# A change to a kernel

A Trainium2 kernel in Tile. Each change is traced through the code before it is run; then its result is given, and at the end why.

## The inputs

From the reference program:

~~~python
D_MODEL = 1024
BATCH = 1
SEQ = 256
DEPTH = 2
GRID_W = 64
CTX_LEN = 256
HEAD_DIM = 64
N_MIXERS = 4
GROUP_W = D_MODEL // N_MIXERS
HEADS = GROUP_W // HEAD_DIM
KV_HEADS_A = HEADS // 2
KV_HEADS_D = HEADS // 2
DIFF_DIM = HEAD_DIM // 2
WINDOW = 128
BLOCK_Q = 128
NA_ROWS = 8
NA_COLS = 16
ROPE_BASE = 10000.0
N_EXPERTS = 16
N_EXPERT_GROUPS = 4
EXPERTS_PER_GROUP = N_EXPERTS // N_EXPERT_GROUPS
TOP_K = 2
D_EXPERT = D_MODEL // 2
MOE_BLOCK = 256
ADA_CHUNKS = 6
EPS = 1e-6
NEG = -1e30
F32 = jnp.float32
COL_SIZES = (HEADS * HEAD_DIM, KV_HEADS_A * HEAD_DIM, KV_HEADS_A * HEAD_DIM,
             HEADS * HEAD_DIM, HEADS * HEAD_DIM, HEADS * HEAD_DIM,
             HEADS * 2 * DIFF_DIM, HEADS * 2 * DIFF_DIM, HEADS * HEAD_DIM,
             HEADS * HEAD_DIM, KV_HEADS_D * HEAD_DIM, KV_HEADS_D * HEAD_DIM)
D_IN = sum(COL_SIZES)
kernel_name = "hybrid_headgroup_diffusion_moe_trunk"
_drawn_inputs = setup_inputs
def setup_inputs(seed: int = 0) -> dict:
    key = jax.random.key(seed)
    ks = jax.random.split(key, 23)
    D = D_MODEL
    def nrm(k, shape, s):
        return jax.random.normal(k, shape, jnp.float32) * s
    def gain(k, shape):
        return 1.0 + 0.02 * jax.random.normal(k, shape, jnp.float32)
    return {
        "x": nrm(ks[0], (BATCH, SEQ, D), 1.0),
        "c": nrm(ks[1], (BATCH, D), 1.0),
        "ctx": nrm(ks[2], (BATCH, CTX_LEN, D), 1.0),
        "c_ctx": nrm(ks[3], (D,), 1.0),
        "ada_w": nrm(ks[4], (DEPTH, D, ADA_CHUNKS * D), 0.25 * D ** -0.5),
        "ada_b": nrm(ks[5], (DEPTH, ADA_CHUNKS * D), 0.02),
        "norm_mix_g": gain(ks[6], (DEPTH, D)),
        "norm_ffn_g": gain(ks[7], (DEPTH, D)),
        "w_in": nrm(ks[8], (DEPTH, D, D_IN), D ** -0.5),
        "qk_g_win": gain(ks[9], (DEPTH, 2, HEAD_DIM)),
        "qk_g_na": gain(ks[10], (DEPTH, 2, HEAD_DIM)),
        "qk_g_diff": gain(ks[11], (DEPTH, 2, DIFF_DIM)),
        "qk_g_gqa": gain(ks[12], (DEPTH, 2, HEAD_DIM)),
        "sink_win": nrm(ks[13], (DEPTH, HEADS), 0.5),
        "rpb_na": nrm(ks[14], (DEPTH, HEADS, 2 * NA_ROWS - 1, 2 * NA_COLS - 1), 0.1),
        "lambda_diff": nrm(ks[15], (DEPTH, 4, DIFF_DIM), 0.1),
        "out_gain": gain(ks[16], (DEPTH, D)),
        "w_out": nrm(ks[17], (DEPTH, D, D), D ** -0.5),
        "router_w": nrm(ks[18], (D, N_EXPERTS), D ** -0.5),
        "router_b": nrm(ks[19], (N_EXPERTS,), 0.01),
        "w_gate": nrm(ks[20], (DEPTH, N_EXPERTS, D, D_EXPERT), D ** -0.5),
        "w_up": nrm(ks[21], (DEPTH, N_EXPERTS, D, D_EXPERT), D ** -0.5),
        "w_down": nrm(ks[22], (DEPTH, N_EXPERTS, D_EXPERT, D), D_EXPERT ** -0.5),
    }
def setup_inputs(seed=0):
    import zlib
    import numpy as np
    out = dict(_drawn_inputs(seed))
    spreads = {}
    factors = {'norm_mix_g': 5.553,
     'norm_ffn_g': 3.436,
     'qk_g_win': 8.0,
     'qk_g_na': 8.0,
     'qk_g_diff': 8.0,
     'qk_g_gqa': 8.0,
     'sink_win': 8.0,
     'rpb_na': 6.792,
     'lambda_diff': 4.655,
     'out_gain': 8.0}
    for name, (base, spread) in spreads.items():
        noise = np.random.default_rng([zlib.crc32(name.encode()), seed]).standard_normal(out[name].shape)
        drawn = base * np.exp(spread * noise) if base else spread * noise
        out[name] = __import__('jax').numpy.asarray(drawn.astype(out[name].dtype))
    for name, factor in factors.items():
        out[name] = (out[name] * factor).astype(out[name].dtype)
    return out
~~~

## The kernel

This version passes the check below. Parts that the changes do not touch are left out, as marked.

~~~python
import math
from contextlib import ExitStack, nullcontext
import numpy as np
import concourse.bass as bass
import concourse.tile as tile
from concourse import mybir
from concourse.ap import dram_disjoint_views
from concourse.masks import make_identity
F32 = mybir.dt.float32
F32R = mybir.dt.float32r
F16 = mybir.dt.float16
BF16 = mybir.dt.bfloat16
I32 = mybir.dt.int32
AF = mybir.ActivationFunctionType
OP = mybir.AluOpType
AX = mybir.AxisListType
D = 1024
L = 2
# ... lines 19 to 21 left out
NE = 16
# ... lines 23 to 27 left out
NC = (0, 5)
ND = 1
NB = ((4, 5, 7, 3, 6, 8, 2, 1, 0), (1, 3, 4, 0, 5, 2, 6, 7, 8))
PK = dict(c=(0, 16), nmg=(16, 16), og=(32, 16), rw=(48, 128), nfg=(176, 16), ab=(192, 16))
PKN = 208
RW = dict(g=(0, 2 * 448), sink=(896, 8), rb=(904, 16), lam=(920, 256))
RWN = 1176
CN = dict(rope=(0, 2 * 192), bm=(384, 64))
# ... lines 36 to 42 stand in the diff
    nc = tc.nc
    ctx = ExitStack()
    V, S, G, PE = nc.vector, nc.scalar, nc.gpsimd, nc.tensor
    def pool(name, bufs=1, space=None, stack=None, side=None):
        kw = {} if space is None else dict(space=space)
        if side is not None:
# ... lines 49 to 56 left out
    def psum(tag):
        return ps.tile([128, 512], F32, name=tag, bufs=dict(mm=2, ada=1, tr=2, S=2, o=1)[tag])
    def pinned(ins):
        tc.keep_in_program_order(ins)
    def prefer(l, *by):
        return tc.high_priority(by[l])
    rots = dict()
    def psum_x(tag, l, n):
        if l == 0:
            return psum(tag)
        rots[tag] = rots.get(tag, 0) + 1
        return psum("ada" if rots[tag] % n == 0 else tag)
    jobs = []
# ... lines 70 to 76 stand in the diff
        rings[tag] = pl
        for i in range(len(order)):
            pl.tile([128, 2048], F32, name=f"w{tag}{i}", bufs=1)
        slots_free.extend((tag, i) for i in order)
        pump()
    def add_tile(tag, t):
        fixed[tag, 0] = t
        slots_free.append((tag, 0))
        pump()
    def slot(x):
        return fixed[x] if x in fixed else rings[x[0]].tile([128, 2048], F32, name=f"w{x[0]}{x[1]}", bufs=1)
    def drop_ring(tag):
        assert all(x[0] != tag for x in used)
        slots_free[:] = [x for x in slots_free if x[0] != tag]
    def stream(out, in_):
        with tc.issue_after(state["dma"]) if state["dma"] is not None else nullcontext():
            state["dma"] = nc.sync.dma_start(out, in_).ins
# ... lines 94 to 100 stand in the diff
            slots_free.remove(x)
            t = slot(x)
            tv = t.rearrange("p (k n) -> p k n", n=view)
            stream(tv, src.rearrange("(k p) n -> p k n", p=128))
            issued.append((nm, x, tv))
            state["emit"] += 1
# ... lines 107 to 114 stand in the diff
        for _ in range(n):
            slots_free.append(used.pop(0))
        pump()
    ada_q = []
    def jobs_ada(n):
        for _ in range(n):
            l, cg, k = ada_q.pop(0)
            jobs.append((f"ada{l}{cg}", 2048, a["ada_w"][l, 128 * k:128 * k + 128, 2048 * cg:2048 * cg + 2048]))
    for l in range(L):
# ... lines 124 to 127 left out
    order = [nm for g in GROUPS for nm in CHUNKS[g]]
    def job_in(l, nm):
        jobs.append((f"in{l}{nm}", 256, a["w_in"][l, :, CH[nm]:CH[nm] + 256]))
    for l in range(L):
        if l == 0:
            job_in(0, order[0])
            for j in range(4):
                for h in range(2):
# ... lines 136 to 142 stand in the diff
        for g in GROUPS:
            c0 = 128 * YC[g]
            jobs.append((f"out{l}{g}", 1024, a["w_out"][l, c0:c0 + 256]))
        for e in range(NE + 1):
            for hk in range(2):
                for nm in ("w_gate", "w_up"):
                    if e < NE:
                        jobs.append((f"e{l}", 512, a[nm][l, e, 512 * hk:512 * hk + 512]))
# ... lines 151 to 156 stand in the diff
    rw, cn, tri = tab[:, 0:RWN], tab[:, RWN:RWN + CNN], tab[:, RWN + CNN:RWN + CNN + 256]
    def pkv(nm):
        o, n = PK[nm]
        return pk[:, o:o + n]
    def rwv(nm):
        o, n = RW[nm]
        return rw[:, o:o + n]
    scr2 = const.tile([128, 2, 8, 32], F32, name="sc")
    sc, rwp = scr2[:, 0], scr2[:, 1]
    V.memset(sc, 0.0)
    e1 = small.tile([128, 16], F32, name="c_e", bufs=1)
    S.activation(e1, pkv("c"), AF.Exp, scale=-1.0)
    V.tensor_scalar(e1, e1, 1.0, None, op0=OP.add)
    V.reciprocal(e1, e1)
    V.tensor_mul(sc[:, :, 0:2], pkv("c").rearrange("p (k s) -> p k s", s=2), e1.rearrange("p (k s) -> p k s", s=2))
    X = {}
    def load_X(p, src, ts, dma):
        xx = p.tile([128, len(ts), D], F32, name=f"x{ts[0]}")
        for i, t in enumerate(ts):
            X[t] = xx[:, i]
            dma(X[t], src[128 * t:128 * t + 128])
# ... lines 178 to 194 left out
    def late_consts():
# ... lines 196 to 211 left out
        V.tensor_scalar(C["tri"][:, 0], iot, pcol, -NEG, op0=OP.is_gt, op1=OP.mult)
        V.tensor_scalar(C["tri"][:, 1], iot, pcol, -NEG, op0=OP.is_lt, op1=OP.mult)
# ... lines 214 to 217 left out
        for nm, n, b in (("rep64", 64, 0), ("rep32", 32, 64)):
# ... lines 219 to 226 left out
        for t in range(4):
            V.tensor_scalar(C["tid"][:, t, 0:1], pcol, 128.0 * t - 1024.0, None, op0=OP.add)
            V.tensor_scalar(C["tid"][:, t, 1:2], C["tid"][:, t, 0:1], 2.0, None, op0=OP.mult)
# ... lines 230 to 238 left out
        V.tensor_copy(C["rwp"][:, :, 0:16], pkv("rw").rearrange("p (k e) -> p k e", e=16))
        return C
    def rsqrt(out, x, d, c=1.0):
        V.tensor_scalar(x, x, 1.0 / (d * c * c), EPS / (c * c), op0=OP.mult, op1=OP.add)
        state["pow"] = G.tensor_tensor(out, x, mhalf[:x.shape[0], :x.shape[1]], op=OP.pow).ins
# ... lines 244 to 250 stand in the diff
            ab = acur["b"] = scr.tile([128, 512], F32, name="abr")
            G.memset(ab, 0.0)
            for s in range(2):
                nc.scalar.dma_start(ab[s:128:32], a["ada_b"][l, 2048 * cg:2048 * cg + 2048].rearrange("(c n) -> c n", c=4))
# ... lines 255 to 262 stand in the diff
        V.tensor_add(ab, pa, ab)
        if cg:
            for s in range(2):
                r0 = ((l * 2 + cg - 1) * 2 + s) * 4
                nc.scalar.dma_start(amd[r0:r0 + 4], ab[s:128:32])
        pt = psum("tr").rearrange("p (q n) -> p q n", n=128)
        for q in range(4):
            PE.transpose(pt[:, q], ab[:, 128 * q:128 * q + 128], ident)
        c0, c1, d0 = ((0, 4, 0), (2, 4, 16), (0, 2, 24))[cg]
        for s in range(2):
            V.tensor_copy(modT[l][:, s, d0:d0 + 4 * (c1 - c0)].rearrange("p (c q) -> p c q", q=4),
                          pt[:, :, 32 * c0 + s:32 * c1:32].rearrange("p q c -> p c q"))
    def ada_block(j, scr):
        pa = psum(("ada", "o")[j % 2])
        with tc.high_priority(200):
            for h in range(2):
                w = next_w(f"blk{j}")
                for k in range(8):
                    c = k % 4
                    PE.matmul(pa[32 * c:32 * c + 32, 256 * h:256 * h + 256], lhsT=sc[:, k], rhs=w[:, k], start=k < 4, stop=k >= 4)
                done_w()
        ab = scr.tile([128, 512], F32, name="abk", bufs=2)
        S.activation(ab, pa, AF.Copy)
# ... lines 286 to 294 left out
    def bcast(dst, l, s, which, dma=nc.scalar.dma_start):
        r0 = mod_row(l, s, which)
        dma(dst.rearrange("p (r n) -> p r n", r=2), amd[r0:r0 + 2].unsqueeze(0).to_broadcast([128, 2, 512]))
    T = {}
    lamt = const.tile([128, 4], F32, name="lamt")
    GA = dict(Aq=(0, 64), Ak=(64, 64), Dq=(128, 64), Dk=(192, 64), Cq=(256, 32), Ck=(288, 32), Bq=(320, 64), Bk=(384, 64))
# ... lines 301 to 307 left out
        for nm in (g + "q", g + "k"):
# ... lines 309 to 318 left out
    def lambdas(l):
# ... lines 320 to 323 left out
        V.tensor_reduce(lamt[:, 0:2], t, axis=AX.X, op=OP.add)
        S.activation(lamt[:, 0:2], lamt[:, 0:2], AF.Exp)
        V.tensor_sub(lamt[:, 2:3], lamt[:, 0:1], lamt[:, 1:2])
        V.tensor_scalar(lamt[:, 3:4], lamt[:, 2:3], lam_init, -1.0, op0=OP.add, op1=OP.mult)
        return lam_init
    def stat(t, scr):
        ss = small.tile([128, 2], F32, name="ss")
        junk = scr.tile([128, 512], F32, name="z", bufs=2).bitcast(BF16)
        S.activation(junk, X[t], AF.Square, accum_out=ss[:, 0:1])
        rsqrt(ss[:, 1:2], ss[:, 0:1], D)
        return ss[:, 1:2]
    def make_hT(l, hTh, hTl, scr, ready):
        gs = small.tile([128, 2, 8], F32, name="gs", bufs=1)
        for s in range(2):
            xns = []
            for t in (2 * s, 2 * s + 1):
                ready(t)
                r = stat(t, scr)
                xn = scr.tile([128, D], F32, name="xn", bufs=4)
                V.tensor_scalar(xn, X[t], r, None, op0=OP.mult)
                xns.append(xn)
            V.scalar_tensor_tensor(gs[:, s], modT[l][:, s, 8:16], 1.0, pkv("nmg")[:, 8 * l:8 * l + 8],
                                   op0=OP.add, op1=OP.mult)
            o = slice(256 * s, 256 * s + 256)
            for kp in range(4):
                pt = psum("tr").rearrange("p (k t n) -> p k t n", k=2, t=2)
                f = scr.tile([128, 2, 256], F32, name="hfull", bufs=2)
                for j in range(2):
                    k = 2 * kp + j
                    for t in range(2):
                        PE.transpose(pt[:, j, t], xns[t][:, 128 * k:128 * k + 128], ident)
                for j in range(2):
                    k = 2 * kp + j
                    S.activation(f[:, j], pt[:, j].rearrange("p t n -> p (t n)"), AF.Identity,
                                 bias=modT[l][:, s, k:k + 1], scale=gs[:, s, k:k + 1])
                hh = hTh[:, 2 * kp:2 * kp + 2, o]
                V.tensor_copy(hh, f)
                (V, G)[kp % 2].tensor_sub(hTl[:, 2 * kp:2 * kp + 2, o], f, hh.bitcast(F32))
    SC = 0.125
    cnt = dict(ev=0, lo=0)
# ... lines 364 to 369 left out
    def split_w(nm, pl, tag, bufs):
        w = next_w(nm)
# ... lines 372 to 379 left out
        done_w()
        return wp
    def products(acc, hT, wp, t, ks, first=True, last=True):
        hh, hl = hT
# ... lines 384 to 388 left out
    def begin(hT, scr, ws):
        hTh, hTl = hT
        gs = small.tile([128, 2, 8], F32, name="gs", bufs=1)
        xns = []
        def norm(t):
            r = stat(t, scr)
            xn = scr.tile([128, D], F32, name="xn", bufs=4)
            V.tensor_scalar(xn, X[t], r, None, op0=OP.mult)
            xns.append(xn)
        nm = order[0]
        wp = split_w(f"in0{nm}", ws, "ws", 5)
        pp = [psum("mm") for _ in range(2)]
        accs = [pp[t // 2][:, 256 * (t % 2):256 * (t % 2) + 256] for t in range(4)]
        for kp in range(4):
# ... lines 403 to 407 left out
            V.scalar_tensor_tensor(gs[:, :, o], modT[0][:, :, 8 + 2 * kp:10 + 2 * kp], 1.0,
                                   pkv("nmg")[:, o].unsqueeze(1).to_broadcast([128, 2, 2]), op0=OP.add, op1=OP.mult)
            for s in range(2):
# ... lines 411 to 420 left out
                hs = hTh[:, o, 256 * s:256 * s + 256]
                V.tensor_copy(hs, f)
                V.tensor_sub(hTl[:, o, 256 * s:256 * s + 256], f, hs.bitcast(F32))
            for t in range(4):
                products(accs[t], hT, wp, t, range(2 * kp, 2 * kp + 2), t % 2 == 0, t % 2 == 1)
        stream(rw, bass.AP(tensor=a["rows"].tensor, offset=a["rows"].offset, ap=[[0, 128], [1, RWN]]))
        stream(cn, a["cn"])
        return {nm: accs}
    class Mixer:
# ... lines 430 to 434 left out
        def project(self, nm, tiles, done):
            l = self.l
            begun = self.begun.pop(nm, None)
            if begun is None:
                with prefer(l, -70, 0):
                    wp = split_w(f"in{l}{nm}", self.ws, "ws", 5)
            n = ADAN[order.index(nm)] if l == 0 else 0
            for i, t in enumerate(tiles):
                if begun is None:
                    acc = psum_x("mm", l, 3)[:, 0:256]
                    products(acc, self.hT, wp, t, range(8))
# ... lines 446 to 449 left out
                if later is not None:
                    self.pending.append(later)
                for _ in range(n * (i + 1) // len(tiles) - n * i // len(tiles)):
                    ada_step(self.ada)
        def flush(self):
            while self.pending:
                self.pending.pop(0)()
        def heads(self, nm, g, nh, d, rope, isq, v=None):
            l, stg = self.l, self.stg
            tiles = list(range(4)) if (not isq or self.need_ctx) else [0, 1]
# ... lines 460 to 464 left out
            dst = [self.st.tile([128, 4, nq], F32R, name=tag, bufs=self.nst[tag]) for _ in range(units // 4)]
            def done(t, acc):
# ... lines 467 to 471 left out
                V.tensor_reduce(ss[:, :nh], sq.rearrange("p (h d) -> p h d", d=d), axis=AX.X, op=OP.add)
                if v is not None:
# ... lines 474 to 476 left out
                with prefer(self.l, -150, -100):
# ... lines 478 to 490 left out
                    V.scalar_tensor_tensor(u3, u3, -1.0 if isq else 1.0, r.unsqueeze(2).to_broadcast([128, nh, d]),
                                           op0=OP.mult, op1=OP.mult)
# ... lines 493 to 520 left out
            self.project(nm, tiles, done)
# ... lines 522 to 548 left out
        def soft(self, s, t, k0, key, h, z, scale=-1.0):
            nm = small.tile([128, 4], F32, name="nm")
# ... lines 551 to 554 left out
            if key == "B" and lat:
# ... lines 556 to 558 left out
                V.scalar_tensor_tensor(b3, b3, -1.0, cn[:, 384:448].unsqueeze(1).to_broadcast([128, 4, 64]),
                                       op0=OP.mult, op1=OP.add)
                V.tensor_add(s[:, 0:256], s[:, 0:256], bb)
            V.tensor_reduce(nm[:, 0:1], s[:, k0:512], axis=AX.X, op=OP.min)
# ... lines 563 to 576 left out
        def attend(self, key, st):
# ... lines 578 to 642 left out
            if key not in self.yT:
                n = 0 if self.need_ctx else GROUPS.index(key) % 2
# ... lines 645 to 648 left out
            for j in range(2):
                V.scalar_tensor_tensor(y[:, j], oT[:, 256 * j:256 * j + 256],
                                       pkv("og")[:, 8 * l + c0 + j:8 * l + c0 + j + 1],
                                       rb[:, 256 * j:256 * j + 256], op0=OP.mult, op1=OP.mult)
        def out_pass(self, keys, w, ts, gate, scr, eng):
            for t in ts:
                for h in range(2):
# ... lines 656 to 662 left out
                    x = X[t][:, 512 * h:512 * h + 512]
                    eng.tensor_add(x, x, z)
                yield t
    h2d = [dram.tile([512 - 256 * l, D], F32, name=f"h2d{l}") for l in range(L)]
    yd = [dram.tile([1024 - 512 * l, D], F32, name=f"yd{l}") for l in range(L)]
    x1d = dram.tile([256, D], F32, name="x1d")
    class Moe:
        order = staticmethod(pinned)
        def __init__(self, l, tiles, pers, scr):
            self.l, self.tiles, self.scr = l, tiles, scr
            nt = self.nt = len(tiles)
            CAP = self.CAP = CAPS[l]
            self.tiles_m = 4 if CAP > 64 else 2
            self.posm = pers.tile([128, nt, NE], F32, name="posm")
# ... lines 677 to 684 left out
            for s in range(ns):
                V.scalar_tensor_tensor(self.gs[:, s], modT[l][:, s, 24:32], 1.0, pkv("nfg")[:, 8 * l:8 * l + 8],
                                       op0=OP.add, op1=OP.mult)
# ... lines 688 to 699 left out
        def persistent(self, pers):
            nt, CAP = self.nt, self.CAP
            self.wts = pers.tile([128, nt, 2], F32, name="wts")
            self.idx_g = pers.tile([CAP, NE], I32, name="idxg")
            self.idx64 = pers.tile([128, NE], I32, name="idx64")
            self.idx32 = pers.tile([128, NE], I32, name="idx32") if CAP > 64 else None
            self.idv = pers.tile([128, nt, NE, 2], F16, name="idv")
            self.isl = pers.tile([128, 2, 2, NE], F32, name="isl")
            self.ydv = dram_disjoint_views(yd[self.l][:, :], 2 * NE)
            self.gb, self.sb = {}, {}
            l, scr = self.l, self.scr
            nfg = scr.tile([128, D], F32, name="h2", bufs=3)
            nc.scalar.dma_start(nfg, bass.AP(tensor=a["norm_ffn_g"].tensor, offset=a["norm_ffn_g"].offset + l * D,
                                             ap=[[0, 128], [1, D]]))
            for s in range(2):
                gb = self.gb[s] = scr.tile([128, D], F32, name=f"gb{s}")
                sb = self.sb[s] = scr.tile([128, D], F32, name=f"sb{s}")
                bcast(sb, l, s, 3)
                bcast(gb, l, s, 4)
                V.scalar_tensor_tensor(gb, gb, 1.0, nfg, op0=OP.add, op1=OP.mult)
        def keep(self, i, t, r, ex):
            h2 = self.scr.tile([128, D], F32, name="h2", bufs=3)
            nc.scalar.activation(h2, X[t], AF.Copy, scale=r)
            G.tensor_tensor(h2, h2, self.gb[t // 2], op=OP.mult)
            G.tensor_tensor(h2, h2, self.sb[t // 2], op=OP.add)
            nc.sync.dma_start(h2d[self.l][128 * i:128 * i + 128], h2)
        def token_tile(self, t):
            l, scr, i = self.l, self.scr, self.tiles.index(t)
# ... lines 728 to 730 left out
            for hk in range(2):
                pt = psum("tr").rearrange("p (q n) -> p q n", n=128)
                for k in range(4):
                    PE.transpose(pt[:, k], X[t][:, 512 * hk + 128 * k:512 * hk + 128 * k + 128], ident)
# ... lines 735 to 744 left out
            V.scalar_tensor_tensor(self.score[:, i], plt, r, self.cb[:, s], op0=OP.mult, op1=OP.add)
            ex = S.activation(self.score[:, i], self.score[:, i], AF.Exp, scale=-1.0)
            self.keep(i, t, r, ex.ins)
        def route(self):
# ... lines 749 to 756 left out
            def rank(src, g, nm):
# ... lines 758 to 762 left out
                V.tensor_reduce(rk, d, axis=AX.X, op=OP.add)
# ... lines 764 to 766 left out
            V.scalar_tensor_tensor(sel4, rk, 2.0, sel4, op0=OP.is_lt, op1=OP.mult)
            gsc = scr.tile([128, nt * 4], F32, name="gsc")
            V.tensor_reduce(gsc, sel4, axis=AX.X, op=OP.add)
# ... lines 770 to 775 left out
            for o, v, op in ((Mb, 2.0, OP.is_lt), (M, 2.0, OP.is_lt), (oh[:, 1], 1.0, OP.is_equal),
                             (oh[:, 0], 0.0, OP.is_equal))[:4 if CAP > 64 else 2]:
                ins = V.scalar_tensor_tensor(o.rearrange("p t (g x) -> p (t g) x", x=4), rk, v, grb, op0=op, op1=OP.mult).ins
            if self.late is not None:
                with tc.issue_after(ins):
# ... lines 781 to 786 left out
            V.scalar_tensor_tensor(posm, pp[:, :n16].rearrange("p (t e) -> p t e", e=16), 1.0, M, op0=OP.add, op1=OP.mult)
            self.tables(oh, M, pp)
        def tables(self, oh, M, pp):
# ... lines 790 to 797 left out
            def rest():
                V.tensor_mul(wv, oh, score.unsqueeze(1).to_broadcast([128, 2, nt, 16]))
                V.tensor_reduce(w2, wv, axis=AX.X, op=OP.add)
                V.tensor_add(wsum, w2[:, 0], w2[:, 1])
                V.reciprocal(wsum, wsum)
                V.tensor_mul(self.wts.rearrange("p t k -> p k t"), w2, wsum.unsqueeze(1).to_broadcast([128, 2, nt]))
                V.tensor_reduce(self.mx[:, 0:1], pp[:, n16:n16 + 16], axis=AX.X, op=OP.max)
                V.tensor_copy(self.mxi, self.mx[0:1, 0:1])
            self.rest = rest
        def slot_batch(self, e0, n, bank="o"):
# ... lines 808 to 816 left out
            def spread():
                pr = psum("S")
                self.order(PE.matmul(pr[:, 0:n], lhsT=C["rep64"][:CAP], rhs=dd[:CAP, :n], start=True, stop=True))
                V.tensor_scalar(self.idx64[:, c4], pr[:, 0:n], 2.0, C["half"][:, 0:1], op0=OP.mult, op1=OP.add)
                if CAP > 64:
                    self.order(PE.matmul(pr[:, 8:8 + n], lhsT=C["rep32"][:CAP], rhs=dd[:CAP, :n], start=True, stop=True))
                    V.tensor_scalar(self.idx32[:, c4], pr[:, 8:8 + n], 4.0, C["half"][:, 1:2], op0=OP.mult, op1=OP.add)
# ... lines 824 to 827 left out
        def start(self):
            spread = self.slot_batch(0, 2)
            self.gsl = []
            for i in range(2):
                gt = t4k.tile([128, D], F32, name="t4k", bufs=4)
# ... lines 833 to 837 left out
        def slots(self, n, pos_ap, idv_ap, p_i, scr):
            nt = self.nt
            for i in range(nt):
                o_ = scr.tile([128, 128], F16, name="ohs", bufs=16)
                V.tensor_scalar(o_[:, :n], iot1[:, :n], pos_ap(i), None, op0=OP.is_equal)
                self.order(PE.matmul(p_i, lhsT=o_[:, :n], rhs=idv_ap(i), start=i == 0, stop=i == nt - 1))
# ... lines 844 to 847 left out
        def scatter(self, ix, y, parts, view=None):
            yo = yd[self.l] if view is None else self.ydv[view]
# ... lines 850 to 852 left out
        def to_xT(self, gt, n):
            xT = self.p2.tile([128, 8, 128], F32, name="xT", bufs=2)[:, :, :n]
            for hk in range(2):
                pt = psum("tr").rearrange("p (q n) -> p q n", n=128)
                for k in range(4):
                    self.order(PE.transpose(pt[:, k, :n], gt[:n, 512 * hk + 128 * k:512 * hk + 128 * k + 128], ident[:n, :n]))
                evac(xT[:, 4 * hk:4 * hk + 4], pt[:, :, :n], every=2)
            return xT
        def tokens(self, e):
            xT = self.to_xT(self.gsl[e % 2], self.CAP)
            if e + 2 < NE:
                self.gather(self.gsl[e % 2][:self.CAP], self.idx_g[:, e + 2:e + 3])
            return xT
        def first(self, e, between=None):
            l, CAP = self.l, self.CAP
            xT = self.xt.pop(e)
            pa = psum("mm")
            pb = psum(("ada", "o")[e % 2]) if CAP > 64 else None
            for hk in range(2):
                w = [next_w(f"e{l}"), next_w(f"e{l}")]
                for k in range(4):
                    for c in range(self.tiles_m):
                        m = 128 // self.tiles_m
                        t = c % (64 // m)
                        self.order(PE.matmul(pa[m * c:m * c + m], lhsT=xT[:, 4 * hk + k, m * t:m * t + m],
                                             rhs=w[m * c // 64][:, k], start=hk == 0 and k == 0, stop=hk == 1 and k == 3))
                if CAP > 64:
                    for k in range(4):
                        for c in range(4):
                            self.order(PE.matmul(pb[32 * c:32 * c + 32, 0:256], lhsT=xT[:, 4 * hk + k, 64:96],
                                                 rhs=w[c // 2][:, k, 256 * (c % 2):256 * (c % 2) + 256],
                                                 start=hk == 0 and k == 0, stop=hk == 1 and k == 3))
                done_w(2)
                if hk == 0 and between is not None:
                    between()
            return pa, pb
        def tk(self):
            t = t4k.tile([128, D], F32, name="t4k", bufs=4)
            self.sg2 = t[64:128, 0:256]
            return t[0:64, 0:512], t[0:64, 512:1024]
        def wide(self):
            t = t4k.tile([128, D], F32, name="t4k", bufs=4)
            return t[:, 0:512], t[:, 512:1024]
        def hidden(self, pa, pb):
            p2 = self.p2
            sg, h = self.tk()
            S.activation(sg, pa[0:64], AF.Silu)
            V.tensor_mul(h, sg, pa[64:128])
            pt = psum("tr").rearrange("p (q n) -> p q n", n=64)
            n = 4
            for k in range(4):
                self.order(PE.transpose(pt[:, k], h[:, 128 * k:128 * k + 128], ident[0:64, 0:64]))
            if pb is not None:
# ... lines 906 to 908 left out
                for k in range(2):
                    self.order(PE.transpose(pt[:, 4 + k], h2[:, 128 * k:128 * k + 128], ident[0:64, 0:64]))
                n = 6
            hT = p2.tile([128, 8 if self.CAP > 64 else 4, 64], F32, name="hT", bufs=2 if self.CAP > 64 else 1)
            S.activation(hT[:, :n], pt[:, :n], AF.Copy)
            self.hT = hT
        def second(self, e):
# ... lines 916 to 923 stand in the diff
                        m = 128 // self.tiles_m
# ... lines 925 to 938 stand in the diff
            for i, h in ((0, slice(0, 512)), (1, slice(512, 768)))[:2 if self.CAP > 64 else 1]:
                S.activation(g[:, h], self.g5[1][:, h], AF.Copy, scale=self.isl[:, i, 1, e:e + 1])
                V.scalar_tensor_tensor(g[:, h], self.g5[0][:, h], self.isl[:, i, 0, e:e + 1], g[:, h],
                                       op0=OP.mult, op1=OP.add)
            return g
        def store(self, e, py, py2):
# ... lines 945 to 949 left out
            if py2 is not None:
                y2 = p2.tile([128, 256], F32, name="y2", bufs=2)
                V.tensor_mul(y2, py2[:, 0:256], g[:, 512:768])
                self.scatter(self.idx32[:, e:e + 1], y2, 4, 2 * e + 1)
        def experts(self, p2):
            self.p2, self.xt = p2, {}
            self.start()
            self.fetch(0)
# ... lines 958 to 963 stand in the diff
            return self.slot_batch(e + 4, 4, "S") if e % 4 == 0 and e + 4 < NE else None
        def fetch(self, e):
            if e < NE:
                self.xt[e] = self.tokens(e)
        def next(self, e, p):
            def between():
# ... lines 970 to 972 left out
                if spread is not None:
                    spread()
                self.rows_back()
            if e + 1 < NE:
# ... lines 977 to 980 left out
        def overflow(self):
            l, nt, CAP, p2 = self.l, self.nt, self.CAP, self.p2
            state["dma"] = None
            v = nc.values_load(self.mxi[:1, :1], min_val=0, max_val=512)
            with tc.If(v > CAP):
                ecol = p2.tile([128, 1], F32, name="ecol")
                V.memset(ecol, 0.0)
                with tc.For_i(0, NE, 1) as ei:
                    eq = p2.tile([128, 16], F32, name="eq")
                    V.tensor_scalar(eq, iot[:, 0:16], ecol, None, op0=OP.is_equal)
                    V.tensor_scalar(ecol, ecol, 1.0, None, op0=OP.add)
                    pe_ = p2.tile([128, nt, 16], F32, name="pe_")
                    eqb = eq.unsqueeze(1).to_broadcast([128, nt, 16])
                    V.tensor_mul(pe_, self.posm, eqb)
                    pos = p2.tile([128, nt], F32, name="pos")
                    V.tensor_reduce(pos, pe_, axis=AX.X, op=OP.add)
                    idc = p2.tile([128, nt, 2], F16, name="idc")
                    for k in range(2):
                        V.tensor_mul(pe_, self.idv[:, :, :, k], eqb)
                        idf = p2.tile([128, nt], F32, name="idf")
                        V.tensor_reduce(idf, pe_, axis=AX.X, op=OP.add)
                        V.tensor_copy(idc[:, :, k], idf)
                    for b in range(-(-(128 * nt - CAP) // 128)):
                        posb = p2.tile([128, nt], F32, name="posb")
                        V.tensor_scalar(posb, pos, -float(CAP + 128 * b), None, op0=OP.add)
                        pi = psum("o")
                        self.slots(128, lambda i: posb[:, i:i + 1], lambda i: idc[:, i], pi[:, 0:2], p2)
                        ix = p2.tile([128, 2], I32, name="ix")
                        V.tensor_add(ix, pi[:, 0:2], C["offs"])
                        self.gather(self.gsl[0], ix[:, 0:1])
                        y = self.general(ei, self.to_xT(self.gsl[0], 128))
                        for c in range(2):
                            h = slice(512 * c, 512 * c + 512)
                            z = p2.tile([128, 512], F32, name="y", bufs=2)
                            for s, op in enumerate((OP.is_lt, OP.is_ge)):
                                ms = p2.tile([128, 1], F32, name="ms")
                                V.tensor_scalar(ms, ix[:, 1:2], 512.0, None, op0=op)
                                g = p2.tile([128, 512], F32, name="wk", bufs=2)
                                r = mod_row(l, s, 5) + c
                                nc.sync.dma_start(g, amd[r:r + 1].to_broadcast([128, 512]))
                                if s:
                                    V.scalar_tensor_tensor(z, g, ms, z, op0=OP.mult, op1=OP.add)
                                else:
                                    V.tensor_scalar(z, g, ms, None, op0=OP.mult)
                            V.tensor_mul(y[:, h], y[:, h], z)
                        self.scatter(ix[:, 1:2], y, 1)
        def general(self, ei, xT):
# ... lines 1028 to 1033 left out
                    nc.sync.dma_start(wk, a[nm][l, bass.ds(ei, 1), 128 * k:128 * k + 128].rearrange("e p n -> p e n"))
                    PE.matmul(pg, lhsT=xT[:, k], rhs=wk[:, 0], start=k == 0, stop=k == 7)
                pgs.append(pg)
            sg, h = self.wide()
            S.activation(sg, pgs[0], AF.Silu)
            V.tensor_mul(h, sg, pgs[1])
# ... lines 1040 to 1046 stand in the diff
                py = psum("S")
                for f in range(4):
                    wk = p2.tile([128, 1, 512], F32, name="wk", bufs=2)
                    nc.sync.dma_start(wk, a["w_down"][l, bass.ds(ei, 1), 128 * f:128 * f + 128,
                                                      512 * hf:512 * hf + 512].rearrange("e p n -> p e n"))
# ... lines 1052 to 1065 stand in the diff
            self.tw = self.twp[:, :, 0:3 * NE].rearrange("p t (e x) -> p t e x", x=3)
            self.wsum = pers.tile([128, self.nt], F32, name="wsum")
            self.h2s = {}
        def keep(self, i, t, r, ex):
            hi, lo = self.h2s[i] = [t4k.tile([128, D], F32R, name="t4k", bufs=4) for _ in range(2)]
            def late():
                V.scalar_tensor_tensor(lo, X[t], r, hi.bitcast(F32), op0=OP.mult, op1=OP.subtract)
            with tc.issue_after(ex):
                S.activation(hi, X[t], AF.Copy, scale=r)
# ... lines 1075 to 1077 left out
        def modulated(self, xT, px, d):
            sc, sh = self.gs[:, 0, d:d + 1], modT[self.l][:, 0, 16 + d:17 + d]
            if d % 2:
                V.tensor_scalar(xT, px, sc, sh, op0=OP.mult, op1=OP.add)
            else:
                S.activation(xT, px, AF.Identity, bias=sh, scale=sc)
        def tables(self, oh, M, pp):
# ... lines 1085 to 1087 left out
            for t in range(nt):
                G.tensor_scalar(tw[:, t, :, 0], iot[:, 0:16], 0.0, C["tok"][:, t:t + 1], op0=OP.mult, op1=OP.add)
            G.tensor_copy(self.twp[:, :, 3 * NE:], tw[:, :, 0, 0:1])
            ms = scr2[:, 0, 0:nt, 0:NE]
            V.tensor_mul(ms, M, self.score)
            V.tensor_reduce(self.mx[:, 0:1], pp[:, n16:n16 + 16], axis=AX.X, op=OP.max)
            def rest():
                V.tensor_reduce(wsum, ms, axis=AX.X, op=OP.add)
                V.reciprocal(wsum, wsum)
                V.tensor_mul(ms, ms, wsum.unsqueeze(2).to_broadcast([128, nt, 16]))
                V.tensor_copy(tw[:, :, :, 1], ms)
                V.tensor_sub(tw[:, :, :, 2], ms, tw[:, :, :, 1].bitcast(F32))
                V.tensor_copy(self.mxi, self.mx[0:1, 0:1])
            self.rest = rest
# ... lines 1102 to 1110 left out
        def batch(self, e0):
            p2, nt, n, OH = self.p2, self.nt, 4, self.OH
            xT = p2.tile([128, 8, 64 * n], F32, name="xTb")
            for dp in range(4):
                px = psum(("tr", "mm")[dp % 2]).rearrange("p (d n) -> p d n", d=2)
                for j in range(2):
                    d = 2 * dp + j
                    for i in range(2 * nt):
                        self.order(PE.matmul(px[:, j].rearrange("p (e x) -> p e x", x=64),
# ... lines 1120 to 1125 left out
        def weights(self, e0):
            p2, nt, n, OH = self.p2, self.nt, 4, self.OH
            pw = psum("S")
            for e in range(n):
                for t in range(nt):
                    self.order(PE.matmul(pw[:, 8 * e:8 * e + 4], lhsT=OH[t][:, e].rearrange("p c x -> p (c x)"),
# ... lines 1132 to 1135 left out
            V.tensor_reduce(sw[:, :, 1:2], pv[:, :, 1:3], axis=AX.X, op=OP.add)
# ... lines 1137 to 1145 left out
        def wide(self):
            t = self.p2.tile([128, D], F32, name="sgh")
            return t[:, 0:512], t[:, 512:1024]
        def store(self, e, py, py2):
# ... lines 1150 to 1156 left out
            V.scalar_tensor_tensor(y, py, sw[:, 1:2], self.gate, op0=OP.mult, op1=OP.mult)
# ... lines 1158 to 1161 left out
            def add():
                for t in range(nt):
                    for c in range(2):
                        self.order(PE.matmul(self.acc[t, c], lhsT=oT[:, t], rhs=ys[:, c], start=False, stop=e == NE - 1))
            self.todo.append(add)
        def rows_back(self):
            while self.todo:
                self.todo.pop(0)()
        def experts(self, p2):
# ... lines 1171 to 1178 left out
            for (t, c), acc in self.acc.items():
                self.order(PE.matmul(acc, lhsT=ident, rhs=X[t][:, 512 * c:512 * c + 512], start=True, stop=False))
            self.rest()
            self.weights(0)
            add_tile("x", xx.rearrange("p t n -> p (t n)"))
            for e in range(NE):
                more = e % 4 == 2 and e + 2 < NE
# ... lines 1186 to 1193 left out
        def finish(self, p2):
            self.p2 = p2
            x = slot([y for y in slots_free if y[0] == "a"][0])
            for t in range(self.nt):
                X[t] = x[:, D * t:D * t + D]
                for c in range(2):
                    h = slice(512 * c, 512 * c + 512)
                    if c:
                        V.tensor_copy(X[t][:, h], self.acc[t, c])
                    else:
                        S.activation(X[t][:, h], self.acc[t, c], AF.Copy)
            self.overflow()
            for t in range(self.nt):
                (nc.sync, nc.scalar)[t].dma_start(a["out"][128 * t:128 * t + 128], X[t])
        def overflow(self):
            nt, CAP, p2 = self.nt, self.CAP, self.p2
            state["dma"] = None
            v = nc.values_load(self.mxi[:1, :1], min_val=0, max_val=512)
            with tc.If(v > CAP):
                ecol = p2.tile([128, 1], F32, name="ecol")
                V.memset(ecol, 0.0)
                with tc.For_i(0, NE, 1) as ei:
# ... lines 1216 to 1222 left out
                    V.tensor_reduce(pos[:, :, 0], pe_, axis=AX.X, op=OP.add)
                    V.tensor_add(pe_, self.tw[:, :, :, 1].bitcast(F32), self.tw[:, :, :, 2].bitcast(F32))
                    V.tensor_mul(pe_, pe_, eqb)
                    V.tensor_reduce(pos[:, :, 1], pe_, axis=AX.X, op=OP.add)
                    for b in range(-(-(128 * nt - CAP) // 128)):
# ... lines 1228 to 1242 left out
                        for t in range(nt):
                            V.tensor_scalar(OH[t], OH[t], pos[:, t, 1:2], None, op0=OP.mult)
# ... lines 1245 to 1248 left out
                            for c in range(2):
# ... lines 1250 to 1257 left out
                                V.tensor_add(X[t][:, h], X[t][:, h], z)
# ... lines 1259 to 1262 left out
    for l in range(L):
        need_ctx = l < L - 1
        tiles = list(range(4)) if need_ctx else [0, 1]
        P, Q = sides[l], sides[1 - l]
# ... lines 1267 to 1269 left out
        hp = pool(f"hT{l}", stack=stP, side=P)
        hT = [hp.tile([128, 8, 512], F32R, name=f"hT{i}") for i in range(2)]
        ws = pool(f"ws{l}", stack=stP, side=P)
        stg = pool(f"stg{l}", stack=stP, side=P)
        with ExitStack() as st4:
            hs = pool(f"hs{l}", stack=st4, side=P)
            begun = {}
            if l == 0:
# ... lines 1278 to 1284 stand in the diff
            stM.close()
            stX.close()
            add_ring(pool("ringd", side=Q), "d", range(ND))
        lam_init = lambdas(l)
        tables(l, GROUPS[0])
        m = Mixer(l, need_ctx, lam_init)
        m.hT, m.ada, m.begun = hT, ap_, begun
# ... lines 1292 to 1294 left out
        m.nst = dict(st=5) if need_ctx else dict(st=3, stq=3)
        m.nPT = 3 if need_ctx else 2
        for g, g1 in zip(GROUPS, GROUPS[1:]):
            m.chunks(g)
            with tc.issue_after(state["pow"]):
# ... lines 1300 to 1305 left out
        dma = stream if NC[l] else nc.scalar.dma_start
        stX = ExitStack()
        xx = load_X(pool(f"X{l}", stack=stX, side=P), a["xc"] if l == 0 else x1d, tiles, dma)
# ... lines 1309 to 1311 left out
        scr = pool(f"op{l}", stack=stR, side=P)
        gate = {}
        for s in range(len(tiles) // 2):
            gate[s] = scr.tile([128, D], F32, name=f"gate{s}") if need_ctx else t4k.tile([128, D], F32, name="t4k", bufs=4)
            bcast(gate[s], l, s, 2, dma)
        add_ring(ring_c, "c", range(NC[l]))
        moe = (Moe if l < L - 1 else MoeOnChip)(l, tiles, pers, scr)
# ... lines 1319 to 1323 left out
        w = {k: next_w(f"out{l}{k}") for k in GROUPS[:-1]}
        for _ in m.out_pass(GROUPS[:-1], w, tiles, gate, scr, G):
            pass
        done_w(3)
        w = {g: next_w(f"out{l}{g}")}
        for t in m.out_pass((g,), w, tiles, gate, scr, V):
            moe.token_tile(t)
        done_w()
        moe.route()
        if l < L - 1:
            moe.rest()
        stR.close()
        if l == L - 1:
            add_tile("t", tab)
        stM = ExitStack()
        p2 = pool(f"moe{l}", stack=stM, side=P)
        if l < L - 1:
            moe.g5 = {}
            for s in range(len(tiles) // 2):
                g = moe.g5[s] = p2.tile([128, 768], F32, name=f"g5{s}")
# ... lines 1344 to 1347 left out
                    nc.sync.dma_start(g[32 * c:32 * c + 32, 512:768],
                                        amd[r + c // 2:r + c // 2 + 1, 256 * (c % 2):256 * (c % 2) + 256].to_broadcast([32, 256]))
        else:
            moe.gate = p2.tile([128, 512], F32, name="gh")
            for c in range(2):
# ... lines 1353 to 1361 stand in the diff
        if l == L - 1:
            moe.finish(pool("ov", side=Q))
        if l < L - 1:
            fin = pool(f"fin{l}", stack=stM, side=P)
    stM.close()
# ... lines 1367 to 1393 left out
def _layout(i):
# ... lines 1395 to 1401 left out
    for nm, src in (("nmg", "norm_mix_g"), ("nfg", "norm_ffn_g")):
# ... lines 1403 to 1408 left out
    rows = np.zeros((RWN,), np.float32)
    for l in range(2):
        rows[448 * l:448 * l + 448] = np.concatenate([
            g["qk_g_win"][l].ravel(), g["qk_g_gqa"][l].ravel(), g["qk_g_diff"][l].ravel(), g["qk_g_na"][l].ravel()])
    rows[896:904] = g["sink_win"].ravel()
    rows[904:920] = g["router_b"]
    rows[920:1176] = g["lambda_diff"].ravel()
    o["rows"] = rows
# ... lines 1417 to 1431 left out
    for nm in ("ada_w", "ada_b", "w_in", "w_gate", "w_up", "w_down", "norm_ffn_g"):
# ... lines 1433 to 1444 left out
_NAMES = ["xc", "pk", "rows", "cn", "rpbt", "ada_w", "ada_b", "w_in", "w_out", "norm_ffn_g", "w_gate", "w_up", "w_down"]
def kernel(**inputs):
# ... lines 1447 to 1456 left out
    args["out"] = nc.dram_tensor("out_0_dram", (SEQ, D), F32, kind="ExternalOutput").ap()
# ... lines 1458 to 1460 left out
    return r.results[0]["out_0_dram"].reshape(1, SEQ, D)
~~~

## The check

Each version is built for the chip and then run in the instruction-level simulator with its race detector on. The run must end, and the outputs must be finite and agree with the reference within bounds. A version can fail by a data race, a semaphore race, a deadlock, NaN or inf, wrong values, a read of memory that it has not written, or a refusal by the build. The simulator fills memory that was never written with NaN and refuses most reads of bytes that still belong to an earlier tile. Tile gives a tile its slot at its first write; tiles of one tag take their slots in the order in which the code first writes them, while other ready work may be reordered; a deadlock over slots is found when the kernel is built.

## Change 1, to the kernel above

~~~diff
--- before.py
+++ after.py
@@ -36,7 +36,8 @@
 CNN = 448
 GROUPS = ("C", "B", "A", "D")
 CHUNKS = dict(A=("Aq", "Akv"), B=("Bq", "Bk", "Bv"), C=("Cq", "Ck", "Cv"), D=("Dq", "Dkv"))
-ADAN = (0, 3, 5, 5, 4, 4, 5, 5, 4, 5)
+ADAN = (0, 3, 4, 4, 3, 4, 4, 3, 3, 4)
+LATE = ("ada12",)
 CH = dict(Aq=0, Akv=256, Bq=512, Bk=768, Bv=1024, Cq=1280, Ck=1536, Cv=1792, Dq=2048, Dkv=2304)
 YC = dict(A=0, B=2, C=4, D=6)
 def body(tc, a, dbg=None):
@@ -70,7 +71,7 @@
     slots_free = []
     rings = {}
     fixed = {}
-    state = dict(emit=0, dma=None)
+    state = dict(emit=0, dma=None, held=())
     issued = []
     used = []
     def add_ring(pl, tag, order):
@@ -94,7 +95,9 @@
     def pump():
         while slots_free and state["emit"] < len(jobs):
             nm, view, src = jobs[state["emit"]]
-            xs = [y for y in slots_free if y[0] == "a" or nm[0] in "eo"]
+            if nm in state["held"]:
+                break
+            xs = [y for y in slots_free if (y[0] == "b" if nm in LATE else y[0] == "a" or nm[0] in "eo")]
             if not xs:
                 break
             x = xs[0]
@@ -107,8 +110,7 @@
     def next_w(nm):
         if not issued:
             pump()
-        n, tag, t = issued.pop(0)
-        assert n == nm, (n, nm)
+        n, tag, t = issued.pop([x[0] for x in issued].index(nm))
         used.append(tag)
         return t
     def done_w(n=1):
@@ -136,7 +138,7 @@
                     c0 = 1024 * h + 256 * j
                     jobs.append((f"blk{j}", 256, a["ada_w"][0, :, c0:c0 + 256]))
         for i, nm in enumerate(order):
-            if l or i:
+            if i:
                 job_in(l, nm)
             if l == 0:
                 jobs_ada(ADAN[i])
@@ -151,6 +153,10 @@
             for hk in range(2):
                 if e:
                     jobs.append((f"e{l}", 1024, a["w_down"][l, e - 1, 256 * hk:256 * hk + 256]))
+            if l == 0 and e == NE - 1:
+                job_in(1, order[0])
+        if l == 0:
+            jobs_ada(8)
     pk = const.tile([128, PKN], F32, name="pk")
     nc.scalar.dma_start(pk, a["pk"])
     tab = const.tile([128, 2048], F32, name="tab")
@@ -244,7 +250,7 @@
     modT = [const.tile([128, 2, 32], F32, name=f"modT{l}") for l in range(L)]
     amd = dram.tile([32, 512], F32, name="amd")
     acur = {}
-    def ada_step(scr):
+    def ada_step(scr, order=lambda ins: None):
         l, cg, k = ada_run.pop(0)
         if k == 0:
             acur["p"] = psum("ada")
@@ -255,8 +261,8 @@
         pa, ab = acur["p"], acur["b"]
         w = next_w(f"ada{l}{cg}")
         for c in range(4):
-            PE.matmul(pa[32 * c:32 * c + 32], lhsT=sc[:, k], rhs=w[:, 0, 512 * c:512 * c + 512],
-                      start=k == 0, stop=k == 7)
+            order(PE.matmul(pa[32 * c:32 * c + 32], lhsT=sc[:, k], rhs=w[:, 0, 512 * c:512 * c + 512],
+                            start=k == 0, stop=k == 7))
         done_w()
         if k < 7:
             return
@@ -916,8 +922,7 @@
             l, hT = self.l, self.hT
             py = psum("S")
             py2 = psum("S") if self.CAP > 64 else None
-            for hf in range(2):
-                wd = next_w(f"e{l}")
+            def main(hf, wd):
                 for g in range(2):
                     f = 2 * hf + g
                     for c in range(self.tiles_m):
@@ -925,14 +930,26 @@
                         t, h = c % (64 // m), 512 * (m * c // 64)
                         self.order(PE.matmul(py[m * c:m * c + m], lhsT=hT[:, f, m * t:m * t + m], rhs=wd[:, g, h:h + 512],
                                              start=f == 0, stop=f == 3))
-                if py2 is not None:
-                    for g in range(2):
-                        f = 2 * hf + g
-                        for c in range(4):
-                            self.order(PE.matmul(py2[32 * c:32 * c + 32, 0:256],
-                                                 lhsT=hT[:, 4 + f % 2, 32 * (f // 2):32 * (f // 2) + 32],
-                                                 rhs=wd[:, g, 256 * c:256 * c + 256], start=f == 0, stop=f == 3))
-                done_w()
+            def rest(hf, wd):
+                for g in range(2):
+                    f = 2 * hf + g
+                    for c in range(4):
+                        self.order(PE.matmul(py2[32 * c:32 * c + 32, 0:256],
+                                             lhsT=hT[:, 4 + f % 2, 32 * (f // 2):32 * (f // 2) + 32],
+                                             rhs=wd[:, g, 256 * c:256 * c + 256], start=f == 0, stop=f == 3))
+            if py2 is not None and e == NE - 1:
+                wd = [next_w(f"e{l}") for _ in range(2)]
+                for part in (main, rest):
+                    for hf in range(2):
+                        part(hf, wd[hf])
+                done_w(2)
+            else:
+                for hf in range(2):
+                    wd = next_w(f"e{l}")
+                    main(hf, wd)
+                    if py2 is not None:
+                        rest(hf, wd)
+                    done_w()
             self.store(e, py, py2)
         def gates(self, e):
             g = self.p2.tile([128, 768], F32, name="gsel", bufs=2)
@@ -958,6 +975,8 @@
             p = self.first(0, lambda: self.fetch(1))
             for e in range(NE):
                 q = self.next(e, p)
+                if e == NE - 1:
+                    self.overflow()
                 self.second(e)
                 p = q
         def later_slots(self, e):
@@ -1040,7 +1059,7 @@
             pt = psum("tr").rearrange("p (q n) -> p q n", n=128)
             for k in range(4):
                 PE.transpose(pt[:, k], h[:, 128 * k:128 * k + 128], ident)
-            hT = p2.tile([128, 4, 128], F32, name="hT", bufs=2)
+            hT = p2.tile([128, 4, 128], F32, name="hTg")
             S.activation(hT, pt, AF.Copy)
             y = p2.tile([128, D], F32, name="yo")
             for hf in range(2):
@@ -1052,14 +1071,17 @@
                     PE.matmul(py, lhsT=hT[:, f], rhs=wk[:, 0], start=f == 0, stop=f == 3)
                 V.tensor_copy(y[:, 512 * hf:512 * hf + 512], py)
             return y
-        def combine(self, t, scr):
-            yy = scr.tile([128, 2, D], F32, name="yy", bufs=3)
+        def rows(self, scr):
+            self.yy = {}
+            for t in self.tiles:
+                yy = self.yy[t] = scr.tile([128, 2, D], F32, name="yy", bufs=4)
+                for k in range(2):
+                    stream(yy[:, k], yd[self.l][256 * t + k:256 * t + 256:2])
+        def combine(self, t):
             for k in range(2):
-                stream(yy[:, k], yd[self.l][256 * t + k:256 * t + 256:2])
-            for k in range(2):
-                V.scalar_tensor_tensor(X[t], yy[:, k], self.wts[:, t, k:k + 1], X[t], op0=OP.mult, op1=OP.add)
+                V.scalar_tensor_tensor(X[t], self.yy[t][:, k], self.wts[:, t, k:k + 1], X[t], op0=OP.mult, op1=OP.add)
             if t < 2:
-                nc.sync.dma_start(x1d[128 * t:128 * t + 128], X[t])
+                nc.scalar.dma_start(x1d[128 * t:128 * t + 128], X[t])
     class MoeOnChip(Moe):
         def persistent(self, pers):
             self.twp = pers.tile([128, self.nt, 3 * NE + 1], F32R, name="tw")
@@ -1278,7 +1300,10 @@
                 load_X(hs, a["xc"], range(4), nc.scalar.dma_start)
                 begun = begin(hT, hs, ws)
             else:
-                make_hT(l, *hT, hs, lambda t: moe.combine(t, fin))
+                moe.rows(fin)
+                state["held"] = ()
+                pump()
+                make_hT(l, *hT, hs, moe.combine)
         if l == 0:
             C.update(late_consts())
         else:
@@ -1353,9 +1378,12 @@
                 r = mod_row(l, 0, 5) + c
                 nc.scalar.dma_start(moe.gate[64 * c:64 * c + 64], amd[r:r + 1].to_broadcast([64, 512]))
         with ExitStack() as stE:
+            if l < L - 1:
+                state["held"] = tuple(f"in1{nm}" for nm in order[1:])
             moe.experts(pool(f"moee{l}", stack=stE, side=P))
             if l < L - 1:
-                moe.overflow()
+                for _ in range(8):
+                    ada_step(moe.p2, pinned)
         drop_ring("c")
         drop_ring("b")
         stB.close()
~~~

### Trace

**Step 1, the hunks in order.**
- `ADAN` changes to a new split, and `LATE = ("ada12",)` is new.
- `ada_step` gains an `order` argument.
- `state["held"]` is new. `pump` breaks on held names and sends LATE jobs to ring `b` only.
- `next_w` pops by name instead of from the front.
- The job list moves `in1<order[0]>` between the w_down jobs of experts 14 and 15, and puts 8 ada jobs after the last of layer 0.
- `second` is split into `main` and `rest`, and takes both weights at e == 15.
- `overflow` moves before `second(15)`.
- `general` uses a tile `hTg`.
- `rows` is split from `combine`: `yy` has bufs 3→4, and the x1d store moves from sync to scalar.
- `rows`, the release of `held` and a `pump` come before `make_hT`.
- `held` is set before the experts, and eight `ada_step(moe.p2, pinned)` follow them.

**Step 2, the ada counts.** The old sum is 0+3+5+5+4+4+5+5+4+5 = 40. The new running sum is 0,3,7,11,14,18,22,25,28,32, and `jobs_ada(8)` adds 8 to give 40. The job builder and `project` use the same `ADAN[i]`. The integer split over `len(tiles)` telescopes to n. Steps 1–16 finish layer 0's cg 1 and 2 by i=5. Steps 17–24 finish (1,0) by i=7, and 25–32 finish (1,1) at i=9. This assumes the natural order of `ada_q`, whose filling is left out. The last eight are then (1,2), named "ada12", matching LATE. No group is left half accumulated when attention ends.

**Step 3, is modulation read before it is written?** Group (1,2) writes `modT[1][:, :, 24:32]` and `amd` rows 24–31 (r0 = ((2+1)*2+s)*4 = 24 and 28). Layer 1's `make_hT` reads columns 0:16. Its attention gate, `bcast(..., 2, dma)`, comes from columns 2048–3071, which are cg 1. The readers of 24:32 and gate 5 are in the layer 1 MoE, later in code. Closed.

**Step 4, is `sc` still intact at the late step?** `sc = scr2[:, 0]`. The visible overwriter is `ms = scr2[:, 0, 0:nt, 0:NE]` in `MoeOnChip.tables`, which is layer 1 and comes after all ada steps. `C["rwp"]` appears to be the other half. Nothing printed in layer 0's MoE writes half 0.

**Step 5, can `next_w` miss its name?** `index` raises when the tile was not issued, and `pump` runs only when `issued` is empty or slots are freed. The tail of the list is: gate/up of 15 (4 jobs), w_down of 14 (2), `in1C..`, w_down of 15 (2), ada12 ×8, then the held names. `in1C..` needs an `a` slot and may block the head.

Consumption is `first(15)` 4, `second(14)` 2, then `second(15)` 2. After the last `done_w` of `second(14)`, every job ahead of `in1C..` has been consumed and its slot freed, so an `a` slot is free at the latest then. `done_w` pumps: `in1C..` goes in, and both w_down tiles take any slot. `second(15)` thus finds two "e0" tiles even though it calls `next_w` twice before `done_w(2)`.

ada12 needs `b`. There are nine `b` slots, at most two of them held by w_down. At least seven ada12 tiles are in at once, and the eighth follows by `done_w(2)` at the latest. All eight `ada_step` calls find their tile.

**Step 6, does `b` die while a tile is in it?** The eight steps consume all ada12 before `drop_ring("b")`, each with its `done_w()`. `in1C..` lives in `a`, which is not dropped here. The held names stop `pump`, so nothing else enters.

**Step 7, FIFO bookkeeping.** `used` is filled in `next_w` order and popped in the same order by `done_w`. Popping `issued` out of order leaves `used` true, because the consumers still finish in call order. In layer 1, `project` calls `next_w("in1…")` for order[0], which is found by name, then order[1:], emitted after `state["held"] = ()` and `pump()`. `if i:` avoids a duplicate.

**Step 8, `overflow` before `second(15)`.** What is live across the block? Among others, `self.hT` from `next(15)`, the two w_down tiles, `in1C..` and some ada12 tiles. `general` formerly used tag `hT`; the new `name="hTg"` takes no slot from it and assigns a local, so `self.hT` is kept. `gsl[0]` was last read by `tokens(14)`, and no gather beyond e+2<NE is open. `mxi` is written by `moe.rest()`, called before the experts.

PSUM: `pb` of 15 sits in "o" and `pa` in "mm". Both are read by `hidden`, which must run in `next(15)` since `second(15)` reads its result; the lines are left out. `psum("o")`, "tr" and "S" are then releasable, as `second(14)`'s store is already in the code. `t4k` has four buffers: two are `gsl`, and `tk`'s tile is done before `wide()` needs one. No cycle appears.

**Step 9, DMA order around the If.** `overflow` sets `state["dma"] = None`, so the first `stream` after it carries no `issue_after` edge to one before it. Streams before the block wait only on readers that are also before it, because a slot joins `slots_free` only in `done_w`.

**Step 10, the yd writes.** Overflow writes `yd` whole, then `second(15)` writes views 30 and 31. Do values depend on that order? Each (token, choice) row has one expert and one position, so overflow rows are those beyond CAP and differ from the rows of expert 15's table. `rows` reads `yd` after all scatters in code.

**Step 11, `second(15)` split.** `py` and `py2` are separate "S" tiles, and each keeps `start=f == 0, stop=f == 3` over f=0..3 with the same indices. The start flag clears bits per bank × quadrant (the Trainium skill, PSUM page). Each 32-row output owns its quadrant, and the two tiles own their banks. With `py2` None the else branch is the old code for layer 1.

**Step 12, the late ada steps on PE.** `psum("ada")` has one buffer, whose last user is `pb` of e=14, read long before. `pa` gets four outputs at 32c, each with K=128 and M=32 into its own quadrant, N=512, one bank. `pinned` receives the matmul result exactly as `self.order` does. `abr` comes from `moe.p2`, open until `stE` ends; it is zeroed, then gets its bias rows before `V.tensor_add`.

**Step 13, rows and combine.** Four `yy` tiles with four buffers are filled by eight streams, then read at t=0..3. With three, the fourth would wait for combine(0); none waits now. `self.tiles` has all four in layer 0, and `make_hT` calls `ready(t)` with one argument, matching `combine(self, t)`. The x1d store on the scalar queue reads X[t] after both adds. Layer 1 loads x1d through a tracked tile.

**Step 14, space.** Growth is 2 KiB `abr` and 2 KiB `hTg` in the expert pool, and 8 KiB for `yy`. The ring counts and pools are partly left out, so the total cannot be formed. Ring b's nine 8 KiB slots are gone before `fin` opens.

**Step 15, weighing.** No fault was followed to an end. The riskiest new access is `second(15)`'s read of `self.hT` and both w_down tiles across the conditional block. It is closed by `name="hTg"` and by `pump` in `done_w` after `second(14)`. The residue is the unseen space total, most likely a build refusal if anything, and the unseen `ada_q` order. The forecast is a pass.

Verdict before the run: it passes the check (chance of passing: 80 in 100).

### Result

The version passed the check. It also gave the right result on a Trainium2 chip.

## Why change 1 passed

A near version deadlocked:

~~~text
DeadlockException: Deadlock detected!
Tile hT_7448 (needed by I-7326, BassTileConditionalBlock from kernel.py::1004) is waiting for a slot of tag 'hT' (without tag= or offset=, a tile's tag is its name) of pool 'moee0' (bufs=2); only 1 of that tag's slots is held (by hT_7310), but this control-flow block can't start until as many are free as its body uses.
Tile wb4_7987 (needed by I-7988, InstDMACopy from kernel.py::94) is waiting for a slot of tag 'wb4' (without tag= or offset=, a tile's tag is its name) of pool 'ringb0' (bufs=1); all of that tag's slots are held by wb4_7040.
[cut]
~~~

From that version to this one:

~~~diff
--- before.py
+++ after.py
@@ -1060,5 +1060,5 @@
             for k in range(4):
                 PE.transpose(pt[:, k], h[:, 128 * k:128 * k + 128], ident)
-            hT = p2.tile([128, 4, 128], F32, name="hT", bufs=2)
+            hT = p2.tile([128, 4, 128], F32, name="hTg")
             S.activation(hT, pt, AF.Copy)
             y = p2.tile([128, D], F32, name="yo")
~~~

The easiest place to break was the moved `self.overflow()`. It now stands between `self.next(e, p)` and `self.second(e)` at e == 15, so the tile that `hidden` left in `self.hT` stays live across the `tc.If` block until `second(15)` reads it. `hidden` takes that tile under the tag `hT`, `bufs=2` when CAP > 64.

In the near version `general`, inside the block, allocated `name="hT", bufs=2` from the same pool. The message says a control-flow block cannot start until as many slots are free as its body uses. One of two was held, by `hT_7310`, likely the tile of expert 15. It is released only after `second(15)`, which comes behind the block. The second wait, `wb4_7987` on `wb4_7040`, is likely a consequence.

`name="hTg"` gives the body its own tag, so the live tile takes nothing from it. The rule comes from the message. How the body's need is counted is not printed. In the passing kernel before the change, `moe.overflow()` ran after `moe.experts(...)`, when no `hT` tile was still to be read; that order protected the shared tag.

The trace in hindsight. The forecast was right. Step 8 decided it: it saw that `hTg` "takes no slot" from the live tile, though it never stated that the block, with tag `hT` in its body, would need the `hT` slots for its new tiles free before it starts.

Step 5 is false in "`pump` runs only when `issued` is empty or slots are freed": `add_ring`, `add_tile` and the new explicit `pump()` call it too. Step 9 is false in "a slot joins `slots_free` only in `done_w`": `add_ring` extends the list and `add_tile` appends to it. Neither changes the outcome. These counts hold: 40 and 40, rows 24 to 31, views 30 and 31.

Steps 2, 4, 8 and 14 leaned on left-out lines (`ada_q`, `rwp`, `next`, pool sizes). The pass settles the space and name-order doubts.

To carry over. When a conditional block is moved to a point where a tile is live across it, check every tag its body allocates, helpers included: a slot held by that tile and released only after the block can keep the block from ever starting.
